# A change to a kernel

A Trainium2 kernel in raw Bass. Each change is traced through the code before it is run; then its result is given, and at the end why.

## The inputs

From the reference program:

~~~python
D_MODEL = 1024
BATCH = 1
SEQ = 256
DEPTH = 1
MEM_LEN = 256
D_MIX = D_MODEL
D_RWKV = D_MIX // 2
D_CONV = D_MIX - D_RWKV
RWKV_HEAD = 64
RWKV_HEADS = D_RWKV // RWKV_HEAD
CONV_WIDTH = 31
DECAY_LORA = 64
AAA_LORA = 64
MV_LORA = 32
GATE_LORA = 128
XA_HEADS = 4
XA_HEAD_DIM = D_MODEL // XA_HEADS
D_FF = -(-8 * D_MODEL // (3 * 256)) * 256
RMS_EPS = 1e-6
LN_EPS = 1e-5
GN_EPS = 64e-5
DECAY_SCALE = math.exp(-0.5)
N_RWKV_COLS = 3 * D_RWKV + DECAY_LORA + AAA_LORA + GATE_LORA
N_IN_FIRST = 2 * D_CONV + N_RWKV_COLS
N_IN_REST = N_IN_FIRST + MV_LORA
DEPTH_2 = 2
N_MIXERS = 2
N_A_LAYERS = (DEPTH_2 + N_MIXERS - 1) // N_MIXERS
N_B_LAYERS = DEPTH_2 // N_MIXERS
ATTN_HEAD_DIM = 128
ATTN_HEADS = D_MODEL // ATTN_HEAD_DIM
MOBA_BLOCK = 256
MOBA_TOPK = 3
Q_CHUNK = 128
ROPE_THETA = 10000.0
SSM_EXPAND = 2
SSM_D_INNER = SSM_EXPAND * D_MODEL
SSM_HEAD_DIM = 64
SSM_HEADS = SSM_D_INNER // SSM_HEAD_DIM
SSM_GROUPS = 8
SSM_HEADS_PER_GROUP = SSM_HEADS // SSM_GROUPS
def setup_inputs(seed=0):
    out = dict(first_inputs(seed))
    for name, value in second_inputs(seed + 1).items():
        if name != "x":
            out[name + "_2"] = value
    return out
def setup_inputs(seed=0):
    import zlib
    import numpy as np
    out = dict(_drawn_inputs(seed))
    spreads = {}
    factors = {'conv_ln_b': 3.551,
     'k_k': 7.281,
     'lnx_b': 4.956,
     'ffn1_norm_2': 3.38,
     'ffn2_norm_2': 3.835,
     'attn_q_norm_2': 8.0,
     'attn_k_norm_2': 8.0,
     'ssm_conv_b_2': 4.496,
     'ssm_norm_2': 8.103}
    for name, (base, spread) in spreads.items():
        noise = np.random.default_rng([zlib.crc32(name.encode()), seed]).standard_normal(out[name].shape)
        drawn = base * np.exp(spread * noise) if base else spread * noise
        out[name] = __import__('jax').numpy.asarray(drawn.astype(out[name].dtype))
    for name, factor in factors.items():
        out[name] = (out[name] * factor).astype(out[name].dtype)
    return out
~~~

## The kernel

This version passes the check below. Parts that the changes do not touch are left out, as marked.

~~~python
import math
from collections import namedtuple
from contextlib import ExitStack
import concourse.bass as bass
from concourse import mybir
F32 = mybir.dt.float32
F32R = mybir.dt.float32r
I32 = mybir.dt.int32
ALU = mybir.AluOpType
ACT = mybir.ActivationFunctionType
AX = mybir.AxisListType
P = 128
# ... lines 13 to 15 left out
KC = D // P
# ... lines 17 to 29 left out
FIRST = {}
_n = 0
for _name, _count in STREAM:
    FIRST[_name] = _n
# ... lines 34 to 40 left out
CCOLS = [("ident", 128), ("pair", 128), ("ones", 128), ("upper", 128), ("future", 128),
         ("s_lt_t", 64), ("s_le_t", 64), ("eye64", 64), ("off1T", 64), ("off", 384), ("inv_freq", 64), ("zeros", 64), ("rmask", 4), ("gsel", 8)]
# ... lines 43 to 51 left out
def build_program(nc, W, cols, rows, post_gains, consts, x_in, mem_in, pos_in, out):
    with ExitStack() as ctx:
# ... lines 54 to 60 left out
        h_hi = sb("h_hi", KC * T, F32R)[:].rearrange("p (c t) -> p c t", c=KC)
        h_lo = sb("h_lo", KC * T, F32R)[:].rearrange("p (c t) -> p c t", c=KC)
# ... lines 63 to 65 left out
        wdt_hi, wdt_lo = g_hi_t[:, 0:256], g_hi_t[:, 256:512]
        acs_hi, gsel = g_hi_t[0:64, 512:768], g_hi_t[0:64, 768:776]
        acs_mov = g_lo_t[0:64, :].rearrange("p (t r l) -> p t r l", t=TT, r=4)
# ... lines 69 to 82 left out
        ident_r, future_r = rounded[:, 0:P], rounded[:, P:2 * P]
        PS = ctx.enter_context(nc.psum_tensor("PS", [P, 8, 512], F32))
        def pc(name, i=0, n=1):
            at = PAT[name][0] + i
            return ptab[:, at:at + n]
# ... lines 88 to 162 left out
        bcT = region(o, 4096).rearrange("p (c t) -> p c t", c=16); o += 4096
# ... lines 164 to 171 left out
        LT = xn_t[:, 0:1024].rearrange("p (q r l) -> p q r l", q=2, r=4)
        Wd = xn_t[:, 1024:2048].rearrange("p (q r l) -> p q r l", q=2, r=4)
        xdt = region(o, 512).rearrange("p (q n) -> p q n", q=2); o += 512
        xdec = region(o, 512).rearrange("p (q n) -> p q n", q=2); o += 512
# ... lines 176 to 184 left out
        nacs, dec0, eacs = sm(64), sm(32), sm(32)
# ... lines 186 to 188 left out
        NAMES = ("half_done hi_ready lo_ready hT_hi g_mult g_hi_ready yf_ready yf_hi o_hi o_ready ysT_hi "
                 "conv1_ready rounded_ready warm_ready x_part y_first g_dx wdt_split dt_step acsT_step gain_loaded gain_read "
                 "params_loaded x_loaded mem_loaded pos_loaded out_stored dve_step ssq_ready ms_ready "
                 "std_ready xn_ready xT_ready hT_ready silu_ready act_ready yssq_ready yms_ready ystd_ready "
                 "pad_ready pin_ready glu_ready q_mixed lora_ready wa_done g_done decay_ready a_ready g_ready "
                 "kmT_ready vm_ready kkraw_ready kksq_ready kksum_done kkmax_step bonus_in bonus_sum_done "
                 "ab_ready tok_done tok_ready gram_done gram_ready invq_done invq_ready invx_done inv_ready "
# ... lines 196 to 202 stand in the diff
                 "g_yev ys_sq ys_ms ys_std ysn_ready ysT_done ysT_ready").split()
        S = namedtuple("Signals", NAMES)(*[sem(n) for n in NAMES])
        loaded = [sem(f"loaded{r}") for r in range(R)]
        def done(eng, name, slot, i=0):
            eng.wait_ge(S.half_done, LOOP * i + 2 * (FIRST[name] + slot) + 2)
# ... lines 208 to 215 left out
        def _(pool):
            tt = nc.gpsimd.tensor_tensor
            c16 = lambda ap: ap.rearrange("p (s t) -> p s t", s=16)
            for k in range(3):
# ... lines 220 to 223 left out
                pool.dma_start(post_gain[:], post_gains[k:k + 1, :].broadcast_to([P, D])).then_inc(S.gain_loaded, 16)
                if k == 0:
                    for n in range(7):
                        if n == 3:
                            pool.wait_ge(S.kkraw_ready, 1)
                            tt(tmp, kk, kk, ALU.mult).then_inc(S.kksq_ready, 1)
# ... lines 230 to 232 left out
                        tt(tshift.rearrange("p (c t) -> p c t", c=2), pin[:, n % 4, :, 0:T], pin[:, n % 4, :, 1:T + 1],
                            ALU.subtract).then_inc(S.diff_ready, 1)
                    pool.wait_ge(S.bonus_in, 1)
                    pool.wait_ge(S.scan_done, 1)
                    tt(c16(r_f), c16(r_f), Pc[:, :, 1:65], ALU.mult)
                    pool.wait_ge(S.invP_ready, 1)
                    tt(k_f, k_f, invP, ALU.mult).then_inc(S.rk_ready, 1)
                    pool.wait_ge(S.kk_used, 1)
                    tt(c16(kk), c16(kk), Pc[:, :, 0:64], ALU.mult).then_inc(S.rk_ready, 1)
                    pool.wait_ge(S.pin_ready, 11)
                    tt(glu, glu, usig, ALU.mult).then_inc(S.glu_ready, 1)
# ... lines 244 to 249 left out
            for q, src in enumerate((q_r, k_r)):
                s4 = src.rearrange("p (t h d) -> p t h d", t=TT, h=8)
                w2 = rt2.rearrange("p (t h d) -> p t h d", t=TT, h=8)
                pool.wait_ge(S.qk_normed, q + 1)
                if q:
                    pool.wait_ge(S.qk_roped, q)
                for t in range(TT):
                    sin = tr[:, 0, t, :].unsqueeze(1).broadcast_to([P, 8, 64])
                    tt(w2[:, t, :, 0:64], s4[:, t, :, 64:128], sin, ALU.mult)
                    last = tt(w2[:, t, :, 64:128], s4[:, t, :, 0:64], sin, ALU.mult)
                last.then_inc(S.sin_ready, 1)
            pool.wait_ge(S.rows_loaded, 16)
            pool.wait_ge(S.sT_ready, 10)
            pool.wait_ge(S.decay2_done, 2)
            r4 = lambda ap: ap.rearrange("p (r d) -> p r d", r=4)
            b4 = lambda ap: ap.unsqueeze(2).broadcast_to([P, 4, 64])
            def gate(n):
# ... lines 267 to 269 left out
                tt(y, y, z_s[:, t, g * 256:(g + 1) * 256], ALU.mult).then_inc(S.g_yev, 1)
            for n in range(2 * G):
                g, t = n // 2, n % 2
                b = n % 2
                gs = slice(g * 256, (g + 1) * 256)
                if n >= 2:
# ... lines 276 to 285 stand in the diff
                    .then_inc(S.g_dx, 1)
                if n >= 2:
                    gate(n - 2)
            gate(2 * G - 2)
            gate(2 * G - 1)
        @block.sync
        def _(sp):
            for t in range(TT):
                sp.dma_start(X[:, t, :], x_in[t * P:(t + 1) * P, :]).then_inc((S.x_loaded, S.x1_loaded)[t], 16)
# ... lines 295 to 310 left out
        def _(pe):
            mm = nc.tensor.matmul
# ... lines 313 to 323 left out
            def products(out, lhs, rhs, start, stop):
                mm(out, lhs[0], rhs[0], start=start, stop=False)
                mm(out, lhs[0], rhs[1], start=False, stop=False)
                return mm(out, lhs[1], rhs[0], start=False, stop=stop)
            def feat_half(n, bank, j, i=0, normed=None):
                pe.wait_ge(S.lo_ready, LOOP * i + n + 1)
                for c in range(KC):
# ... lines 331 to 333 left out
                    last = products(PS[:, bank, j * T:(j + 1) * T], (w_hi[:, n % H, cs], w_lo[:, n % H, cs]),
                                    (h_hi[:, c, :], h_lo[:, c, :]), c == 0, c == KC - 1)
# ... lines 336 to 339 left out
            def rows_half(n, hi, lo, bank, start, stop, i=0):
                pe.wait_ge(S.lo_ready, LOOP * i + n + 1)
                for t in range(TT):
                    ts = slice(t * P, (t + 1) * P)
                    for h in range(2):
                        hs = slice(h * 512, (h + 1) * 512)
# ... lines 346 to 352 stand in the diff
                    for j in range(2):
                        for h in hs_:
                            hs = slice(h * 512, (h + 1) * 512)
                            last = products(PS[:, bank + 2 * t + h, :], (his[j][:, ts], los[j][:, ts]),
                                            (w_hi[:, (n + j) % H, hs], w_lo[:, (n + j) % H, hs]), False, j == 1)
# ... lines 358 to 366 stand in the diff
                        pe.wait_ge(S.hT_ready, 8 * normed + j + 1)
                    if last_of_x and j == 2 * n - 2:
                        rows_last(2 * (FIRST[name] + first) + j, [h_hi[:, (j + q) % KC, :] for q in range(2)],
                                  [h_lo[:, (j + q) % KC, :] for q in range(2)], bank)
                        break
                    rows_half(2 * (FIRST[name] + first) + j, h_hi[:, j % KC, :], h_lo[:, j % KC, :], bank, j == 0,
                              j == 2 * n - 1)
            def ffn(f):
# ... lines 375 to 380 left out
                def down(b, i=0, ii=0):
                    pe.wait_ge(S.act_ready, ii * 2 + (NB * f + b + 1))
                    if b == NB - 1:
                        rows_last(ffn_half(f, "D", b), [g_hi[:, b % 2, j, :] for j in range(2)],
                                  [g_lo[:, b % 2, j, :] for j in range(2)], 0)
                        return
                    for j in range(2):
                        rows_half(ffn_half(f, "D", b) + j, g_hi[:, b % 2, j, :], g_lo[:, b % 2, j, :], 0,
# ... lines 389 to 399 left out
            def attention(a, src_q, src_k, src_v, dtiles, first, causal):
                for h in range(4):
                    for t in range(TT):
                        keys = P if causal and t == 0 else T
                        out_ = PS[:, h, t * T:t * T + keys]
                        if causal:
                            mm(PS[:, h, t * T + t * P:t * T + (t + 1) * P], future_r, ident_r, start=True, stop=False)
# ... lines 407 to 409 left out
                        for q, ks in enumerate(parts):
                            for j in range(dtiles):
                                c = (first + h) * dtiles + j
                                last = mm(PS[:, h, t * T + ks.start:t * T + ks.stop], src_q[:, c, t * P:(t + 1) * P],
# ... lines 414 to 426 left out
                def output(h):
                    pe.wait_ge(S.probT_ready, 4 * a + h + 1)
                    for j in range(dtiles):
                        c = (first + h) * dtiles + j
                        o_ = h * dtiles + j
                        at = o_ % 2 * T
                        for m in range(2):
                            t0 = m * P if causal else 0
                            last = mm(PS[:, o_ // 2, at + t0:at + T], src_v[:, m, c * P:(c + 1) * P],
# ... lines 436 to 443 left out
            pe.wait_ge(S.consts_loaded, 16)
            norm(0)
            pe.wait_ge(S.params_loaded, 16)
            for n in range(11):
# ... lines 448 to 450 left out
                if n == 2:
                    pe.wait_ge(S.lora_ready, 3)
                    for q, rows_ in enumerate((slice(0, 64), slice(64, 128))):
                        for c in range(4):
                            at = PAT["wa_up"][0] + c * P
                            last = mm(PS[:, 4 + 2 * q + c // 2, c % 2 * T:(c % 2 + 1) * T], ptab[rows_, at:at + P],
                                      Q[rows_, 12, :], start=True, stop=True)
                    last.then_inc(S.wa_done, 1)
                if n == 4:
                    pe.wait_ge(S.a_ready, 1)
                    for c in range(4):
                        last = mm(PS[:, 6 + c // 2, c % 2 * T:(c % 2 + 1) * T], pc("g_up", c * P, P), Q[:, 13, :],
# ... lines 463 to 465 left out
                    for c in range(2):
                        last = mm(PS[:, 4 + c, :], cn("pair"), tmp[:, c * 512:(c + 1) * 512], start=True, stop=True)
                    last.then_inc(S.kksum_done, 1)
                if n == 8:
                    pe.wait_ge(S.bonus_in, 1)
                    for c in range(2):
                        last = mm(PS[:, 4 + c, :], cn("pair"), tmpb[:, c * 512:(c + 1) * 512], start=True, stop=True)
# ... lines 473 to 494 left out
            def gram(bank, lhs, rhs, t, at=0):
                for h, ch, c, hp, cp, tok in chunks(t):
                    last = mm(PS[cp:cp + 64, bank + h % 2, at + c * 64:at + (c + 1) * 64],
# ... lines 498 to 500 left out
            def blockmul(bank, lhs, rhs, t):
                for h, ch, c, hp, cp, tok in chunks(t):
                    last = mm(PS[cp:cp + 64, bank, h * 64:(h + 1) * 64], lhs[cp:cp + 64, h * 64:(h + 1) * 64],
# ... lines 504 to 545 left out
            half = lambda g: slice(64 * (g % 2), 64 * (g % 2) + 64)
# ... lines 547 to 589 left out
            def rows_carried(g):
                t, cp = g // 2, 64 * (g % 2)
                for c, cs in enumerate(pairs):
                    last = mm(PS[cp:cp + 64, Y_BANK[g], cs], RT[:, t * 512 + c * P + cp:t * 512 + c * P + cp + 64],
# ... lines 594 to 634 left out
            def mixed_rows(js):
                for j in js:
                    pe.wait_ge(S.yf_ready, [1, 1, 1, 1, 2, 2, 3, 3][j])
                    rows_half(2 * FIRST["w_out"] + j, h_hi[:, j, :], h_lo[:, j, :], 0, j == 0, False)
# ... lines 639 to 648 left out
            rows_last(2 * FIRST["w_out"] + 6, [h_hi[:, j, :] for j in (6, 7)], [h_lo[:, j, :] for j in (6, 7)], 0)
# ... lines 650 to 657 left out
            rows_matrix("vm", 0)
# ... lines 659 to 666 left out
            rows_matrix("wo", 4, last_of_x=True)
# ... lines 668 to 672 left out
            rows_matrix("q", 0, normed=5)
            rows_matrix("k", 4)
            pe.wait_ge(S.qk_evac, 4)
            rows_matrix("v", 0)
# ... lines 677 to 695 left out
            rows_matrix("attn_o", 4, last_of_x=True)
# ... lines 697 to 701 left out
            for n in range(16):
# ... lines 703 to 706 left out
                if n == 0:
                    pe.wait_ge(S.wdt_split, 2)
                    for c in range(KC):
                        cs = slice(c * 32, (c + 1) * 32)
                        last = products(PS[0:32, 3, 0:T], (wdt_hi[:, cs], wdt_lo[:, cs]), (h_hi[:, c, :], h_lo[:, c, :]),
# ... lines 712 to 718 left out
                if n == 5:
                    pe.wait_ge(S.dt_step, 7)
                    for t in range(TT):
                        mm(PS[:, 2, t * 32:(t + 1) * 32], cn("upper"), dta[:, t, :], start=True, stop=True)
                    mm(PS[:, 2, 64:96], cn("ones"), dta[:, 0, :], start=True, stop=True).then_inc(S.acs_done, 1)
                    for t in range(TT):
                        last = mm(PS[0:64, 3, t * P:(t + 1) * P], dta2[:, t, :], cn("upper"), start=True, stop=True)
                    last.then_inc(S.acsT_step, 1)
            def to_tokens(ns):
                for n in ns:
                    if n < 4:
                        pe.wait_ge(S.xbc_ready, 32)
                    else:
                        pe.wait_ge(S.sT_ready, n - 3)
                    for q in range(4):
                        if n < 8:
                            src = xsT[:, n % 4 * 4 + q, n // 4 * P:(n // 4 + 1) * P]
                        else:
                            src = bcT[:, (n - 8) * 4 + q, 0:P]
                        last = nc.tensor.transpose(PS[:, 4 + n % 4, q * P:(q + 1) * P], src, ident)
                    last.then_inc(S.sT_done, 1)
            pe.wait_ge(S.acs_ready, 1)
            pe.wait_ge(S.acsT_step, 4)
# ... lines 742 to 750 stand in the diff
                g, t, b = n // 2, n % 2, n % 2
# ... lines 752 to 760 stand in the diff
                if t == 0:
                    pe.wait_ge(S.g_xdec, g + 1)
                    if g >= 1:
                        pe.wait_ge(S.g_stready, g)
                    mm(PS[:, 6, 0:256], Btok[:, g, :], xdec[:, g % 2, :], start=True, stop=True).then_inc(S.g_st, 1)
                else:
# ... lines 767 to 769 left out
                    mm(PS[:, 7, 0:256], bcT[:, 8 + g, P:T], stT[:, g % 2, :], start=True, stop=True)
                pe.wait_ge(S.g_w, n + 1)
                pe.wait_ge(S.g_xdt, n + 1)
                if n >= 2:
                    pe.wait_ge(S.g_sum, n - 1)
                for r in range(4):
                    last = mm(PS[:, 4 + b, r * 64:(r + 1) * 64], Wd[:, b, r, :], xdt[:, b, r * 64:(r + 1) * 64],
# ... lines 777 to 793 left out
            for n in range(8):
                pe.wait_ge(S.ysT_ready, 2 * n + 2)
                if n == 7:
                    rows_last(2 * (FIRST["ssm_out"] + n), [h_hi[:, j, :] for j in (6, 7)],
                              [h_lo[:, j, :] for j in (6, 7)], 4)
                    break
                for j in range(2):
                    c = (2 * n + j) % KC
                    rows_half(2 * (FIRST["ssm_out"] + n) + j, h_hi[:, c, :], h_lo[:, c, :], 4, n == 0 and j == 0, False)
# ... lines 803 to 807 left out
        def _(act):
            A = nc.scalar.activation
            cursor = [0]
            def split(last, i=0):
                while cursor[0] <= min(last, 2 * NSLOTS - 1):
                    n = cursor[0]
                    if n % 2 == 0:
                        act.wait_ge(loaded[n // 2 % R], i * (16 * LOOP // 2 // R) + 16 * (n // 2 // R + 1))
                    if n >= H:
                        act.wait_ge(S.half_done, LOOP * i + n - H + 1)
                    A(w_hi[:, n % H, :], raw[:, n % (2 * R), :], ACT.Copy).then_inc(S.hi_ready, 1)
                    cursor[0] += 1
            def when_done(name, slot):
                split(2 * (FIRST[name] + slot) + 4)
                done(act, name, slot)
            def warm_sqrt():
                A(warm, warm, ACT.Sqrt)
            def stats(k, src=X, parts=0):
# ... lines 826 to 829 left out
                A(xn[:, 0, :], src[:, 0, :], ACT.Square, accum_out=ssq[:, 0:1]).then_inc(S.ssq_own, 1)
                act.wait_ge(S.ssq_own, 2 * k + 1)
# ... lines 832 to 834 left out
                elif k == 0:
                    act.wait_ge(S.x1_loaded, 16)
# ... lines 837 to 839 left out
                A(xn[:, 1, 512:1024], src[:, 1, 512:1024], ACT.Square, accum_out=ssq[:, 2:3]).then_inc(S.ssq_own, 1)
                act.wait_ge(S.ssq_own, 2 * k + 2)
                act.wait_ge(S.ms_ready, k + 1)
                A(std[:, 1:2], ssq[:, 2:3], ACT.Sqrt, bias=ms[:, 1:2], scale=1.0 / D).then_inc(S.std_ready, 1)
            def to_h(k):
                for c in range(KC):
                    act.wait_ge(S.xT_ready, 4 * k + c // 2 + 1)
                    A(h_hi[:, c, :], PS[:, 4 + c // 2, c % 2 * T:(c % 2 + 1) * T], ACT.Copy, scale=pc("gain", 8 * k + c))\
# ... lines 848 to 853 left out
            def ysquare(k, bank, name, slot):
                act.wait_ge(S.y_first, k + 1)
# ... lines 856 to 859 left out
                act.wait_ge(S.y_half, k + 1)
                A(xn[:, 1, 0:512], PS[:, bank + 2, :], ACT.Square, accum_out=yssq[:, 1:2]).then_inc(S.yssq_ready, 1)
                done(act, name, slot)
# ... lines 863 to 866 left out
            def ffn(f):
                def silu(b, i=0, ii=0):
# ... lines 869 to 876 left out
                    A(g_hi[:, b % 2, :, :].rearrange("p j t -> p (j t)"), sg[:, b % 2, :], ACT.Copy)\
# ... lines 878 to 888 left out
            def attention(a, scale, causal):
                def exps(h):
                    act.wait_ge(S.nmax_ready, 4 * a + h + 1)
                    for t in range(TT):
                        keys, s = (P if causal and t == 0 else T), 2 * h + t
                        last = A(prob[:, s, 0:keys], PS[:, h, t * T:t * T + keys], ACT.Exp, bias=nmax[:, s:s + 1],
                                 scale=scale, accum_out=psum_[:, s:s + 1])
                    last.then_inc(S.exp_ready, 1)
                for h in range(4):
# ... lines 898 to 903 left out
                    for m, t0 in parts:
                        last = A(probT[:, h - 1, m, t0:T], PS[:, 3 + h, m * T + t0:(m + 1) * T], ACT.Copy)
                    last.then_inc(S.probT_ready, 1)
            act.dma_start(ctab[:], consts).then_inc(S.consts_loaded, 16)
            act.dma_start(ptab[:], cols).then_inc(S.params_loaded, 16)
            act.dma_start(rtab[:], rows.broadcast_to([P, NR_])).then_inc(S.rows_loaded, 16)
# ... lines 910 to 918 left out
            for n in range(11):
                when_done("w_in", n)
                if n < 7:
                    if n >= 4:
                        act.wait_ge(S.q_mixed, n - 3)
                    A(pin[:, n % 4, :, 1:T + 1], PS[:, n % 4, :].rearrange("p (c t) -> p c t", c=2), ACT.Copy)\
                        .then_inc(S.pin_ready, 1)
                elif n < 9:
                    A(glu[:, (n - 7) * 512:(n - 6) * 512], PS[:, n % 4, :], ACT.Copy).then_inc(S.pin_ready, 1)
# ... lines 928 to 933 left out
                if n == 2:
                    act.wait_ge(S.q_mixed, 3)
                    for c in range(4):
                        last = A(kk[:, c * T:(c + 1) * T], Q[:, 4 + c, :], ACT.Copy, scale=pc("k_k", c))
                    last.then_inc(S.kkraw_ready, 1)
                    act.wait_ge(S.wa_done, 1)
                    for c in range(4):
                        A(decay[:, c * T:(c + 1) * T], PS[:, 4 + c // 2, c % 2 * T:(c % 2 + 1) * T], ACT.Sigmoid,
                          bias=pc("w0", c))
                    for c in range(4):
                        last = A(a_f[:, c * T:(c + 1) * T], PS[:, 6 + c // 2, c % 2 * T:(c % 2 + 1) * T], ACT.Sigmoid,
                                 bias=pc("a0", c))
                    last.then_inc(S.a_ready, 1)
                    act.wait_ge(S.a_ready, 1)
                    A(invP, decay, ACT.Exp, scale=DECAY).then_inc(S.decay_ready, 1)
                    act.wait_ge(S.decay_ready, 1)
                    A(decay, decay, ACT.Exp, scale=-DECAY).then_inc(S.decay_ready, 1)
                if n == 4:
                    act.wait_ge(S.g_done, 1)
                    A(g_f, PS[:, 6:8, :].rearrange("p a b -> p (a b)"), ACT.Copy).then_inc(S.g_ready, 1)
# ... lines 954 to 958 left out
            for i, (bank, dst, t) in enumerate(((0, V_t, 0), (1, V_t, 1), (2, K_t, 0), (3, K_t, 1),
                                                (6, B_t, 0), (7, B_t, 1))):
                if i % 2 == 0:
                    A(dst[:, t, :], PS[:, bank, :], ACT.Copy).then_inc(S.tok_ready, 1)
            act.wait_ge(S.at_done, 1)
            for t in range(TT):
                A(A_t[:, t, :], PS[:, 4 + t, :], ACT.Copy).then_inc(S.at_ready, 1)
            act.wait_ge(S.trig_step, 1)
            A(trig, trig, ACT.Sin).then_inc(S.trig_step, 1)
            def diagonals(k):
# ... lines 969 to 972 left out
                for i, (c, back) in enumerate(TAP_GROUPS[k]):
                    last = A(diag[k % 2][:, i, :], ident, ACT.Copy, scale=pc("conv_w", (30 - back) * 4 + c))
# ... lines 975 to 978 left out
            for lv in range(5):
                for t in range(TT):
                    act.wait_ge(S.invq_done, 2 * lv + t + 1)
                    A(Qis[t], PS[:, 3 * t, :], ACT.Copy).then_inc(S.invq_ready, 1)
                    if t and lv < TT:
                        act.wait_ge(S.ru_done, lv + 1)
                        A(RU0[:, lv, :], PS[:, 6, :], ACT.Copy).then_inc(S.ru_ready, 1)
# ... lines 986 to 988 left out
            for c in (2, 3):
                last = A(conv[:, c * T:(c + 1) * T], PS[:, 7, (c - 2) * T:(c - 1) * T], ACT.Identity, bias=pc("conv_b", c))
            last.then_inc(S.conv_evac, 1)
            for t in range(TT):
                act.wait_ge(S.u_done, t + 1)
                A(U0[:, t, :], PS[:, t, :], ACT.Copy).then_inc(S.u_ready, 1)
            for g in range(NCK):
                t, cp = g // 2, 64 * (g % 2)
                act.wait_ge(S.yc_done, g + 1)
                A(Y[cp:cp + 64, t, :], PS[cp:cp + 64, [3, 7, 0, 1][g], :], ACT.Copy).then_inc(S.yc_ready, 1)
# ... lines 999 to 1001 left out
            for c in range(4):
                A(YF[:, c, :], PS[:, 6 + c // 2, c % 2 * T:(c % 2 + 1) * T], ACT.Silu, bias=pc("ln_b", c),
                  scale=pc("ln_g", c)).then_inc(S.convY_ready, 1)
            act.wait_ge(S.convY_ready, 4)
            A(h_hi[:, 0:4, :], YF[:, 0:4, :], ACT.Copy).then_inc(S.yf_hi, 1)
# ... lines 1007 to 1009 left out
            for n in range(2):
                cs = slice(4 + 2 * n, 6 + 2 * n)
                act.wait_ge(S.yT_ready, n + 1)
                A(h_hi[:, cs, :], YF[:, cs, :], ACT.Copy).then_inc(S.yf_hi, 1)
# ... lines 1014 to 1022 left out
            for n in range(4):
                when_done("km", n)
                A(kmT[:, 2 * n:2 * n + 2, :], PS[:, 4 + n % 2, :].rearrange("p (c t) -> p c t", c=2), ACT.Copy)\
# ... lines 1026 to 1028 left out
            when_done("vm", 3)
            for b in range(4):
                A(vm[:, b // 2, b % 2 * 512:(b % 2 + 1) * 512], PS[:, b, :], ACT.Copy).then_inc(S.vm_ready, 1)
            to_h(2)
            for n in range(4):
                when_done("wq", n)
                A(qT[:, 2 * n:2 * n + 2, :], PS[:, n, :].rearrange("p (c t) -> p c t", c=2), ACT.Copy)\
                    .then_inc(S.qT_ready, 1)
            attention(0, 1.0 / 16, False)
            def outputs(a, first, banks):
                for n in range(banks):
                    act.wait_ge(S.o_done, [0, 4, 6][a] + n + 1)
                    A(h_hi[:, first + 2 * n:first + 2 * n + 2, :], PS[:, n, :].rearrange("p (c t) -> p c t", c=2),
                      ACT.Copy).then_inc(S.o_hi, 1)
# ... lines 1043 to 1052 left out
            for q, (dst, bank) in enumerate(((q_r, 0), (k_r, 4))):
                when_done("qk"[q], 3)
                for b in range(4):
                    A(dst[:, b * 512:(b + 1) * 512], PS[:, bank + b, :], ACT.Copy).then_inc(S.qk_evac, 1)
# ... lines 1057 to 1060 left out
            when_done("v", 3)
            for b in range(4):
                A(v2[:, b // 2, b % 2 * 512:(b % 2 + 1) * 512], PS[:, b, :], ACT.Copy).then_inc(S.v_ready, 1)
            split(2 * FIRST["attn_o"] + 3)
            for q, dst in enumerate((qT, kT2)):
                act.wait_ge(S.qkT_done, q + 1)
                for n in range(4):
                    A(dst[:, 2 * n:2 * n + 2, :], PS[:, 4 + n, :].rearrange("p (c t) -> p c t", c=2), ACT.Copy)\
                        .then_inc(S.qkT_ready, 1)
            for half in range(2):
                attention(1 + half, 128 ** -0.5, True)
                outputs(1 + half, 4 * half, 2)
            warm_sqrt()
            split(2 * FIRST["attn_o"] + 9)
            norm(6, ("attn_o", 3))
            ffn(2)
# ... lines 1077 to 1082 stand in the diff
                A(dst, ctmp[:, c // 2 % 4, c % 2 * T:(c % 2 + 1) * T], ACT.Silu).then_inc(S.xbc_ready, 1)
            for n in range(16):
                when_done("xbc", n)
                if n >= 4:
                    act.wait_ge(S.xbc_ready, 2 * n - 6)
                for j in range(2):
                    c = 2 * n + j
# ... lines 1090 to 1096 stand in the diff
                    act.wait_ge(S.acsT_step, 1)
                    A(gsel, ctab[0:64, CAT["gsel"][0]:CAT["gsel"][0] + 8], ACT.Copy)
                    A(acs_hi, PS[0:64, 3, 0:T], ACT.Copy).then_inc(S.acsT_step, 1)
                if n == 2:
                    act.wait_ge(S.dt_step, 4)
                    act.wait_ge(S.rows_loaded, 16)
                    A(aexp, row("a_log"), ACT.Exp)
                    A(dte, dte, ACT.Exp, scale=-1.0).then_inc(S.dt_step, 1)
                    act.wait_ge(S.dt_step, 5)
                    A(dte, dte, ACT.Ln, bias=1.0).then_inc(S.dt_step, 1)
                if n:
                    conv_silu(2 * n - 2)
                    conv_silu(2 * n - 1)
# ... lines 1110 to 1117 stand in the diff
                for n in ns:
                    act.wait_ge(S.sT_done, n + 1)
                    if n < 8:
                        dst = xtok[:, n // 4, n % 4 * 512:(n % 4 + 1) * 512]
                    else:
                        dst = Btok[:, (n - 8) * 4:(n - 7) * 4, :].rearrange("p g n -> p (g n)")
# ... lines 1124 to 1132 stand in the diff
            def gated_square(n):
                g, t = n // 2, n % 2
                act.wait_ge(S.g_yev, n + 1)
# ... lines 1136 to 1139 left out
            for n in range(2 * G):
                g, t, b = n // 2, n % 2, n % 2
                act.wait_ge(S.g_cb, n + 1)
                if n >= 2:
# ... lines 1144 to 1150 stand in the diff
                    act.wait_ge(S.g_st, g + 1)
                    if g >= 2:
                        act.wait_ge(S.g_y, n - 2)
# ... lines 1154 to 1161 stand in the diff
            for n in range(2 * G - 3, 2 * G):
                gated_square(n)
            split(2 * FIRST["ssm_out"] + 3)
            for c in range(16):
# ... lines 1166 to 1169 left out
                if c >= KC:
                    split(2 * FIRST["ssm_out"] + c - KC + 4)
                    act.wait_ge(S.half_done, 2 * FIRST["ssm_out"] + c - KC + 1)
                A(h_hi[:, c % KC, :], PS[:, c // 2 % 4, c % 2 * T:(c % 2 + 1) * T], ACT.Copy,
                  scale=pc("ssm_norm", c)).then_inc(S.ysT_hi, 1)
            warm_sqrt()
            split(2 * FIRST["ssm_out"] + 17)
            norm(9, ("ssm_out", 7))
            ffn(4)
        @block.vector
        def _(dve):
# ... lines 1181 to 1187 left out
            def split(last, i=0):
                while cursor[0] <= min(last, 2 * NSLOTS - 1):
                    n = cursor[0]
                    dve.wait_ge(S.hi_ready, LOOP * i + n + 1)
                    v.tensor_tensor(w_lo[:, n % H, :], raw[:, n % (2 * R), :], w_hi[:, n % H, :].bitcast(F32),
                                    ALU.subtract).then_inc(S.lo_ready, 1)
                    cursor[0] += 1
            def when_done(name, slot):
                split(2 * (FIRST[name] + slot) + 4)
                done(dve, name, slot)
# ... lines 1198 to 1207 left out
            def to_h(k):
                for c in range(KC):
                    dve.wait_ge(S.hT_hi, 8 * k + c // 2 * 2 + 2)
                    v.scalar_tensor_tensor(h_lo[:, c, :], PS[:, 4 + c // 2, c % 2 * T:(c % 2 + 1) * T],
                                           pc("gain", 8 * k + c), h_hi[:, c, :].bitcast(F32), ALU.mult, ALU.subtract)\
# ... lines 1213 to 1238 left out
            def residual(bank, factor, name, slot):
# ... lines 1240 to 1243 left out
                dve.wait_ge(S.y_first, first_of_n + 1)
                v.scalar_tensor_tensor(X[:, 0, :], PS[:, bank:bank + 2, :].rearrange("p a b -> p (a b)"), factor, X[:, 0, :],
                                       ALU.mult, ALU.add).then_inc(S.x_part, 2)
                for h in range(2):
                    if h:
                        done(dve, name, slot)
                    else:
                        dve.wait_ge(S.y_half, first_of_n + 1)
# ... lines 1252 to 1254 left out
            def ffn(f):
                def hidden(b, i=0, ii=0):
# ... lines 1257 to 1264 left out
                    v.tensor_tensor(g_lo[:, b % 2, :, :].rearrange("p j t -> p (j t)"), sg[:, b % 2, :],
                                    g_hi[:, b % 2, :, :].rearrange("p j t -> p (j t)").bitcast(F32),
                                    ALU.subtract).then_inc(S.act_ready, 1)
# ... lines 1268 to 1316 left out
            v.tensor_copy(future_r, cn("future")).then_inc(S.rounded_ready, 1)
            v.memset(pin_r[:, 0:2056].rearrange("p (c t) -> p c t", c=8)[:, :, 0:1], 0.0).then_inc(S.pad_ready, 1)
            def shift(n):
                split(2 * n + 4)
                dve.wait_ge(S.diff_ready, 1 + n)
# ... lines 1322 to 1351 left out
            last.then_inc(S.scan_done, 1)
# ... lines 1353 to 1356 left out
            dve.wait_ge(S.scan_done, 1)
# ... lines 1358 to 1369 left out
            v.scalar_tensor_tensor(a_f, kk, -1.0, a_f, ALU.mult, ALU.mult).then_inc(S.kk_used, 1)
            dve.wait_ge(S.kk_used, 1)
# ... lines 1372 to 1435 left out
            for lv in range(5):
                for t in range(TT):
# ... lines 1438 to 1446 left out
                    if lv == 0 and t == 0:
                        for c in range(4):
                            cs = slice(c * T, (c + 1) * T)
                            v.tensor_scalar(bonus[:, cs], bonus[:, cs], pc("lnx_b", c), None, ALU.add)
# ... lines 1451 to 1456 left out
            def carry(g, bank):
                dve.wait_ge(S.gt_done, g)
                v.tensor_tensor(GT[:, g - 1, :, :], PS[:, bank, :].rearrange("p (c d) -> p c d", c=4),
                                cn("pair").unsqueeze(1).broadcast_to([P, 4, P]), ALU.mult).then_inc(S.gt_ready, 1)
# ... lines 1461 to 1480 left out
            b8h = lambda s_, t: s_[:, 8 * t:8 * t + 8].unsqueeze(2).broadcast_to([P, 8, 64])
            def head_stats(t):
# ... lines 1483 to 1486 left out
                step(v.tensor_tensor(y8(t), y8(t), b8h(ymean, t), ALU.subtract))
# ... lines 1488 to 1500 left out
            for t in range(TT):
                v.tensor_scalar(tmp[:, t * 512:(t + 1) * 512], PS[:, 4 + t, :], bag[:, 2 * t:2 * t + 1],
                                crstd[:, t:t + 1], ALU.subtract, ALU.mult).then_inc(S.cn_ready, 1)
            def yf_low(n):
                cs = [slice(0, 4), slice(4, 6), slice(6, 8)][n]
                dve.wait_ge(S.yf_hi, n + 1)
                v.tensor_tensor(h_lo[:, cs, :], YF[:, cs, :], h_hi[:, cs, :].bitcast(F32), ALU.subtract)\
# ... lines 1508 to 1516 left out
            for n in range(2):
                dve.wait_ge(S.ynT_done, n + 1)
                for c in (2 * n, 2 * n + 1):
                    last = v.scalar_tensor_tensor(YF[:, 4 + c, :], PS[:, 4 + n, c % 2 * T:(c % 2 + 1) * T], pc("lnx_g", c),
# ... lines 1521 to 1532 left out
            when_done("km", 0)
            stats(2)
            when_done("vm", 3)
            to_h(2)
            when_done("wq", 3)
            def outputs(a, first, banks):
                for n in range(banks):
                    dve.wait_ge(S.o_hi, [0, 4, 6][a] + n + 1)
                    cs = slice(first + 2 * n, first + 2 * n + 2)
                    v.tensor_tensor(h_lo[:, cs, :], PS[:, n, :].rearrange("p (c t) -> p c t", c=2),
                                    h_hi[:, cs, :].bitcast(F32), ALU.subtract).then_inc(S.o_ready, 1)
# ... lines 1544 to 1554 left out
            dve.wait_ge(S.rows_loaded, 16)
            norm(5, ("ffn1", 32))
            hd = lambda ap: ap.rearrange("p (s d) -> p s d", s=16)
            for q in range(2):
                when_done("qk"[q], 3)
# ... lines 1560 to 1563 left out
            for q, (src, gain) in enumerate(((q_r, "q_gain"), (k_r, "k_gain"))):
# ... lines 1565 to 1568 left out
                step(v.tensor_tensor(hd(src), hd(src), qkr[:, qs].unsqueeze(2).broadcast_to([P, 16, 128]), ALU.mult))
                v.tensor_tensor(hd(src), hd(src), row(gain).unsqueeze(1).broadcast_to([P, 16, 128]), ALU.mult)\
                    .then_inc(S.qk_normed, 1)
                dve.wait_ge(S.qk_normed, q + 1)
                s4 = src.rearrange("p (t h d) -> p t h d", t=TT, h=8)
                w1 = rt1.rearrange("p (t h d) -> p t h d", t=TT, h=8)
                for t in range(TT):
                    cos = tr[:, 1, t, :].unsqueeze(1).broadcast_to([P, 8, 64])
# ... lines 1577 to 1580 left out
                dve.wait_ge(S.sin_ready, q + 1)
                hs_ = lambda ap, a: hd(ap)[:, :, a:a + 64]
                v.tensor_tensor(hs_(src, 0), hs_(rt1, 0), hs_(rt2, 0), ALU.subtract)
# ... lines 1584 to 1591 left out
            ffn(2)
            residual(0, 0.5, "ffn2", 32)
            norm(7, ("ffn2", 32))
# ... lines 1595 to 1604 stand in the diff
                        last = v.tensor_tensor(dt_[:, t * 32:(t + 1) * 32], PS[:, t, 0:32], row("dt_bias"), ALU.add)
                    step(last)
                    step(v.tensor_scalar(dte, dt_, -1.0, None, ALU.mult))
# ... lines 1608 to 1618 left out
                if c == 14:
                    dve.wait_ge(S.acs_done, 1)
                    step(v.tensor_scalar(nacs, PS[:, 2, 0:64], -1.0, None, ALU.mult))
                    v.tensor_tensor(dec0, nacs[:, 0:32], PS[:, 2, 64:96], ALU.add).then_inc(S.acs_ready, 1)
                if c == 18:
                    dve.wait_ge(S.acsT_step, 2)
                    v.tensor_copy(acs_parts[0:32, :], acs_hi[0:32, :].bitcast(F32))
                    step(v.tensor_tensor(acs_parts[32:64, :], PS[32:64, 3, 0:T], acs_hi[32:64, :].bitcast(F32),
                                         ALU.subtract))
                    for t in range(TT):
                        v.tensor_tensor(acs_mov[:, t, :, :],
                                        acs_parts[:, t * P:(t + 1) * P].unsqueeze(1).broadcast_to([64, 4, P]),
                                        ctab[0:64, CAT["rmask"][0]:CAT["rmask"][0] + 4].unsqueeze(2)
                                        .broadcast_to([64, 4, P]), ALU.mult).then_inc(S.acsT_step, 1)
                if c % 2 == 0:
                    when_done("xbc", c // 2)
                dve.wait_ge(S.conv1_ready, c // 2 * 2 + 2)
                ps = PS[:, 4 + c // 2 % 4, c % 2 * T:(c % 2 + 1) * T]
                dst = ctmp[:, c // 2 % 4, c % 2 * T:(c % 2 + 1) * T]
                for back in (1, 2):
                    step(v.scalar_tensor_tensor(dst[:, back:T], ps[:, 0:T - back], pc("sconv_w", (3 - back) * 32 + c),
# ... lines 1640 to 1646 stand in the diff
            b4 = lambda ap: ap.unsqueeze(2).broadcast_to([P, 4, 64])
            def finish(n):
                g, t, b = n // 2, n % 2, n % 2
# ... lines 1650 to 1654 left out
                if t:
                    step(last)
                    step(v.tensor_tensor(r4(dx[:, b, :]), r4(PS[:, 7, 0:256]), b4(eacs[:, 4 * g:4 * g + 4]), ALU.mult))
                    last = v.tensor_tensor(y, y, dx[:, b, :], ALU.add)
                last.then_inc(S.g_sum, 1)
            def group_means(half):
                dve.wait_ge(S.ys_sq, G * (half + 1))
                ms_ = ysms[:, G * half:G * (half + 1)]
                v.tensor_scalar(ms_, ms_, 1.0 / 256, 1e-6, ALU.mult, ALU.add).then_inc(S.ys_ms, 1)
            def group_scales(half):
                dve.wait_ge(S.ys_std, half + 1)
                step(v.reciprocal(ysr[:, G * half:G * (half + 1)], ysstd[:, G * half:G * (half + 1)]))
                for n in range(G * half, G * (half + 1)):
                    y = y_s[:, n % 2, n // 2 * 256:(n // 2 + 1) * 256]
                    v.tensor_scalar(y, y, ysr[:, n:n + 1], None, ALU.mult).then_inc(S.ysn_ready, 1)
            for n in range(2 * G):
                b = n % 2
# ... lines 1672 to 1683 stand in the diff
                    group_scales(0)
            finish(2 * G - 1)
            split(2 * FIRST["ssm_out"] + 3)
            for c in range(16):
# ... lines 1688 to 1690 left out
                if c >= KC:
                    split(2 * FIRST["ssm_out"] + c - KC + 4)
                dve.wait_ge(S.ysT_hi, c // 2 * 2 + 2)
                v.scalar_tensor_tensor(h_lo[:, c % KC, :], PS[:, c // 2 % 4, c % 2 * T:(c % 2 + 1) * T],
                                       pc("ssm_norm", c), h_hi[:, c % KC, :].bitcast(F32), ALU.mult, ALU.subtract)\
                    .then_inc(S.ysT_ready, 1)
            residual(4, 1.0, "ssm_out", 7)
            norm(9, ("ssm_out", 7))
            ffn(4)
            residual(0, 0.5, "ffn4", 32)
def constants():
# ... lines 1702 to 1722 left out
    put("gsel", (head // 4 == np.arange(8)[None, :]) & (np.arange(P)[:, None] < 64))
    put("inv_freq", np.broadcast_to(np.float32(10000.0) ** (-np.arange(64, dtype=np.float32) / np.float32(64)), (P, 64)))
    return c
def kernel(**inputs):
# ... lines 1727 to 1748 left out
    parts = {"w_in": feat(w_in), "km": feat(wkv[:, :D]), "vm": rows(wkv[:, D:]), "w_out": rows(a["w_out"][0]),
# ... lines 1750 to 1753 left out
             "z": np.concatenate([rows(win2[:, :1024]), rows(win2[:, 1024:2048])]), "ssm_out": rows(a["ssm_w_out_2"][0]), "ffn4": ffn2(2, 1)}
# ... lines 1755 to 1763 left out
    values = {"gain": col(np.concatenate(gains)), "ssm_norm": col(a["ssm_norm_2"][0]), "mu": col(a["mu_first"]),
# ... lines 1765 to 1768 left out
              "sconv_b": col(a["ssm_conv_b_2"][0]), "wa_up": wa, "g_up": a["g_up"][0], "w_dt": wdt}
# ... lines 1770 to 1783 left out
~~~

## The check

Each version is built for the chip and then run in the instruction-level simulator with its race detector on. The run must end, and the outputs must be finite and agree with the reference within bounds. A version can fail by a data race, a semaphore race, a deadlock, NaN or inf, wrong values, a read of memory that it has not written, or a refusal by the build. The simulator fills memory that was never written with NaN and refuses most reads of bytes that still belong to an earlier tile. The race detector takes semaphore waits and drains, with what follows from them, as order. Queue order serves between TensorE's matmuls and transposes, except in the row-tile case below; on another engine it does not order a compute instruction's write after an earlier compute instruction's read, whatever the distance. It also counts as data races, when nothing orders them, two engines on one PSUM bank and 32-partition quadrant, reads included; two matmuls from different row tiles of one tiling mode into one bank and quadrant; and two Pool instructions in which different Q7 cores both read or both write the same 16 partitions, the cores being counted from each operand's start partition. A wait on an engine's compute instruction covers its earlier compute instructions. Most reads of SBUF or PSUM bytes last written under another tensor's name are refused, padding included.

## Change 1, to the kernel above

~~~diff
--- before.py
+++ after.py
@@ -196,7 +196,7 @@
                  "at_done at_ready ru_done ru_ready u_done u_ready xa_done xa_ready gt_done gt_ready rt_done rt_ready z_done z_ready yc_done yc_ready ynvar_step  "
                  "yn_ready ynT_done yT_ready conv_ready convT_done cvar_step  cn_ready cnT_done "
                  "convY_ready score_done nmax_ready exp_ready prob_ready probT_done probT_ready o_done qT_ready "
-                 "x1_loaded ssq_own y_half consts_loaded sin_ready qk_normed  rows_loaded diff_ready kk_used scan_done "
+                 "x1_loaded ssq_own y_half z_part consts_loaded sin_ready qk_normed  rows_loaded diff_ready kk_used scan_done "
                  "invP_ready rk_ready g_sum qk_evac qk_sq qk_ms qk_std qk_roped qkT_done qkT_ready v_ready "
                  "trig_step        acs_done acs_ready decay2_done "
                  "diag_ready conv_mm conv_evac conv4_ready xbc_ready z_ready2 sT_done sT_ready g_cb g_lt g_w g_y g_st g_stready g_xdt g_xdec "
@@ -276,10 +276,6 @@
                     pool.wait_ge(S.g_y, n - 1)
                 tt(r4(xdt[:, b, :]), r4(xtok[:, t, gs]), b4(dt_[:, t * 32 + 4 * g:t * 32 + 4 * g + 4]), ALU.mult)\
                     .then_inc(S.g_xdt, 1)
-                if t == 0:
-                    pool.wait_ge(S.g_xdt, n + 1)
-                    tt(r4(xdec[:, g % 2, :]), r4(xdt[:, b, :]), b4(dec0[:, 4 * g:4 * g + 4]), ALU.mult)\
-                        .then_inc(S.g_xdec, 1)
                 if n >= 2:
                     pool.wait_ge(S.g_sum, n - 1)
                 tt(r4(dx[:, b, :]), r4(xtok[:, t, gs]), b4(row("d_skip")[:, 4 * g:4 * g + 4]), ALU.mult)\
@@ -346,7 +342,7 @@
                         last = products(PS[:, bank + 2 * t + h, :], (hi[:, ts], lo[:, ts]),
                                         (w_hi[:, n % H, hs], w_lo[:, n % H, hs]), start, stop)
                 last.then_inc(S.half_done, 1)
-            def rows_last(n, his, los, bank):
+            def rows_last(n, his, los, bank, first=S.y_first, half=S.y_half):
                 pe.wait_ge(S.lo_ready, n + 2)
                 for t, hs_ in ((0, (0, 1)), (1, (0,)), (1, (1,))):
                     ts = slice(t * P, (t + 1) * P)
@@ -358,9 +354,9 @@
                         if t and hs_ == (1,):
                             last.then_inc(S.half_done, 1)
                     if t == 0:
-                        last.then_inc(S.y_first, 1)
+                        last.then_inc(first, 1)
                     elif hs_ == (0,):
-                        last.then_inc(S.y_half, 1)
+                        last.then_inc(half, 1)
             def rows_matrix(name, bank, n=4, first=0, normed=None, last_of_x=False):
                 for j in range(2 * n):
                     if normed is not None:
@@ -742,9 +738,13 @@
             rows_matrix("z", 0)
             to_tokens(range(4))
             pe.wait_ge(S.z_ready2, 4)
-            rows_matrix("z", 0, first=4)
-            to_tokens(range(4, 10))
-            pe.wait_ge(S.z_ready2, 8)
+            z_half = 2 * (FIRST["z"] + 4)
+            for j in range(6):
+                rows_half(z_half + j, h_hi[:, j, :], h_lo[:, j, :], 0, j == 0, False)
+                if j == 3:
+                    to_tokens(range(4, 8))
+            to_tokens(range(8, 10))
+            rows_last(z_half + 6, [h_hi[:, j, :] for j in (6, 7)], [h_lo[:, j, :] for j in (6, 7)], 0, S.z_part, S.z_part)
             pe.wait_ge(S.sT_ready, 10)
             pe.wait_ge(S.acsT_step, 4)
             def front(n):
@@ -752,9 +752,11 @@
                 if n >= 2:
                     pe.wait_ge(S.g_lt, n - 1)
                     pe.wait_ge(S.g_w, n - 1)
-                mm(PS[:, b, :], ident_r, future_r.unsqueeze(1).broadcast_to([P, 4, P]), start=True, stop=False)
-                mm(PS[:, b, :], gsel[:, g:g + 1].broadcast_to([64, P]), acs_mov[:, t, :, :], start=False, stop=True)
-                mm(PS[:, 2 + b, 0:P], bcT[:, g, t * P:(t + 1) * P], bcT[:, 8 + g, t * P:(t + 1) * P],
+                if n < 2:
+                    pe.wait_ge(S.z_ready2, 6 + 2 * n)
+                mm(PS[:, 2 * b, :], ident_r, future_r.unsqueeze(1).broadcast_to([P, 4, P]), start=True, stop=False)
+                mm(PS[:, 2 * b, :], gsel[:, g:g + 1].broadcast_to([64, P]), acs_mov[:, t, :, :], start=False, stop=True)
+                mm(PS[:, 2 * b + 1, 0:P], bcT[:, g, t * P:(t + 1) * P], bcT[:, 8 + g, t * P:(t + 1) * P],
                    start=True, stop=True).then_inc(S.g_cb, 1)
             def back(n):
                 g, t, b = n // 2, n % 2, n % 2
@@ -1077,6 +1079,7 @@
             norm(7, ("ffn2", 32))
             ffn(3)
             norm(8, ("ffn3", 32))
+            A(wdt_hi, pc("w_dt", 0, 256), ACT.Copy).then_inc(S.wdt_split, 1)
             def conv_silu(c):
                 act.wait_ge(S.conv4_ready, c + 1)
                 dst = (xsT if c < 16 else bcT)[:, c % 16, :]
@@ -1090,7 +1093,6 @@
                     A(ctmp[:, n % 4, j * T:(j + 1) * T], PS[:, 4 + n % 4, j * T:(j + 1) * T], ACT.Identity,
                       bias=pc("sconv_b", c), scale=pc("sconv_w", 3 * 32 + c)).then_inc(S.conv1_ready, 1)
                 if n == 0:
-                    A(wdt_hi, pc("w_dt", 0, 256), ACT.Copy).then_inc(S.wdt_split, 1)
                     act.wait_ge(S.dt_step, 1)
                     A(dtT, PS[0:32, 3, 0:T], ACT.Copy).then_inc(S.dt_step, 1)
                 if n == 6:
@@ -1110,8 +1112,16 @@
             conv_silu(30)
             conv_silu(31)
             def z_gate(half):
-                when_done("z", 4 * half + 3)
+                if half:
+                    split(2 * (FIRST["z"] + 7) + 3)
+                    act.wait_ge(S.z_part, 1)
+                else:
+                    when_done("z", 3)
                 for b in range(4):
+                    if half and b == 2:
+                        act.wait_ge(S.z_part, 2)
+                    if half and b == 3:
+                        done(act, "z", 7)
                     at = half * 1024 + b % 2 * 512
                     A(z_s[:, b // 2, at:at + 512], PS[:, b, :], ACT.Silu).then_inc(S.z_ready2, 1)
             def tokens_in(ns):
@@ -1124,9 +1134,9 @@
                     A(dst, PS[:, 4 + n % 4, :], ACT.Copy).then_inc(S.sT_ready, 1)
             z_gate(0)
             tokens_in(range(4))
-            z_gate(1)
             act.wait_ge(S.acsT_step, 4)
             tokens_in(range(4, 10))
+            z_gate(1)
             act.wait_ge(S.acs_ready, 1)
             A(dec0, dec0, ACT.Exp).then_inc(S.decay2_done, 1)
             A(eacs, nacs[:, 32:64], ACT.Exp, scale=-1.0).then_inc(S.decay2_done, 1)
@@ -1144,7 +1154,7 @@
                     act.wait_ge(S.g_w, n - 1)
                 for r in range(4):
                     h = 4 * g + r
-                    last = A(LT[:, b, r, :], PS[:, b, r * P:(r + 1) * P], ACT.Exp,
+                    last = A(LT[:, b, r, :], PS[:, 2 * b, r * P:(r + 1) * P], ACT.Exp,
                              bias=nacs[:, t * 32 + h:t * 32 + h + 1])
                 last.then_inc(S.g_lt, 1)
                 if t == 0:
@@ -1154,8 +1164,8 @@
                     A(stT[:, g % 2, :], PS[:, 6, 0:256], ACT.Copy).then_inc(S.g_stready, 1)
                 if n >= 3:
                     gated_square(n - 3)
-                if n in (2, 4, 6, 8):
-                    split(2 * FIRST["ssm_out"] + n // 2 - 1)
+                if n in (4, 8):
+                    split(2 * FIRST["ssm_out"] + n // 4 + 1)
                 if n == G + 3:
                     act.wait_ge(S.ys_ms, 1)
                     A(ysstd[:, 0:G], ysms[:, 0:G], ACT.Sqrt).then_inc(S.ys_std, 1)
@@ -1595,10 +1605,9 @@
             ffn(3)
             residual(0, 0.5, "ffn3", 32)
             norm(8, ("ffn3", 32))
+            dve.wait_ge(S.wdt_split, 1)
+            v.tensor_tensor(wdt_lo, pc("w_dt", 0, 256), wdt_hi.bitcast(F32), ALU.subtract).then_inc(S.wdt_split, 1)
             for c in range(32):
-                if c == 2:
-                    dve.wait_ge(S.wdt_split, 1)
-                    v.tensor_tensor(wdt_lo, pc("w_dt", 0, 256), wdt_hi.bitcast(F32), ALU.subtract).then_inc(S.wdt_split, 1)
                 if c == 4:
                     dve.wait_ge(S.dt_step, 3)
                     for t in range(TT):
@@ -1640,7 +1649,7 @@
                                                 dst[:, back:T], ALU.mult, ALU.add))
                 v.scalar_tensor_tensor(dst[:, 3:T], ps[:, 0:T - 3], pc("sconv_w", c), dst[:, 3:T], ALU.mult,
                                        ALU.add).then_inc(S.conv4_ready, 1)
-            split(2 * (FIRST["z"] + 8) - 1)
+            split(2 * (FIRST["z"] + 8) + 1)
             dve.wait_ge(S.sT_ready, 10)
             dve.wait_ge(S.decay2_done, 2)
             r4 = lambda ap: ap.rearrange("p (r d) -> p r d", r=4)
@@ -1672,12 +1681,16 @@
                 if n >= 2:
                     dve.wait_ge(S.g_y, n - 1)
                 dve.wait_ge(S.g_lt, n + 1)
-                v.tensor_tensor(Wd[:, b, :, :], LT[:, b, :, :], PS[:, 2 + b, 0:P].unsqueeze(1).broadcast_to([P, 4, P]),
+                if b == 0:
+                    dve.wait_ge(S.g_xdt, n + 1)
+                    v.tensor_tensor(r4(xdec[:, n // 2 % 2, :]), r4(xdt[:, b, :]),
+                                    b4(dec0[:, 2 * n:2 * n + 4]), ALU.mult).then_inc(S.g_xdec, 1)
+                v.tensor_tensor(Wd[:, b, :, :], LT[:, b, :, :], PS[:, 2 * b + 1, 0:P].unsqueeze(1).broadcast_to([P, 4, P]),
                                 ALU.mult).then_inc(S.g_w, 1)
                 if n >= 1:
                     finish(n - 1)
-                if n in (2, 4, 6, 8):
-                    split(2 * FIRST["ssm_out"] + n // 2 - 1)
+                if n in (4, 8):
+                    split(2 * FIRST["ssm_out"] + n // 4 + 1)
                 if n == G + 3:
                     group_means(0)
                 if n == G + 4:
~~~

### Trace

1. Hunks in order.
   - Names: semaphore `z_part` is added.
   - Pool: the `xdec` multiply with its `g_xdt` self-wait and `g_xdec` increment leaves.
   - `rows_last`: parameters `first`, `half`, defaulting to `S.y_first`, `S.y_half`.
   - PE z: the second `rows_matrix("z", ...)` becomes six `rows_half` calls, `to_tokens(4..7)` after j = 3, `to_tokens(8..9)`, then `rows_last` on `z_part`; the `z_ready2` 8 wait goes.
   - PE `front`: banks b and 2 + b become 2b and 2b + 1, with `z_ready2` waits for n < 2.
   - ACT: the `wdt_hi` copy moves ahead of the conv loop.
   - ACT `z_gate(1)`: split bound and waits change, and it moves behind `tokens_in(4..9)`.
   - ACT main loop: `LT` reads bank 2b; splits at n = 4, 8.
   - DVE: `wdt_lo` moves up; the split runs two halves further; DVE now writes `xdec`; `Wd` reads bank 2b + 1; splits at n = 4, 8.

2. `z_part`. `rows_last` gives `last.then_inc(first, 1)` after t = 0 (banks 0, 1) and `last.then_inc(half, 1)` after t = 1, h = 0 (bank 2); both are `z_part` here. The Trainium skill's TensorE page says matmuls complete in program order, so value 1 means banks 0 and 1, value 2 adds bank 2, and `done(act, "z", 7)` covers bank 3. ACT reads b = 0, 1 after value 1, b = 2 after 2, b = 3 after `done`. The counts agree.

3. Halves of the second z matrix. With F = `FIRST["z"]`, `z_half` = 2F + 8. The loop uses halves 2F + 8 to 2F + 13 with chunks 0 to 5, and `rows_last` uses 2F + 14 and 2F + 15 with chunks 6 and 7. Only j = 0 starts the group. `rows_last` increments `half_done` for each of its two halves at h = 1, so the count reaches 2F + 16, as `done` for slot 7 asks. The values are the same sum.

4. Does every half have its split before PE needs it? `rows_half` opens with `pe.wait_ge(S.lo_ready, LOOP * i + n + 1)`, i = 0. So j = 0 needs `lo_ready` 2F + 9, j = 1 needs 2F + 10, j = 2 needs 2F + 11, j = 3 needs 2F + 12. DVE increments `lo_ready` once per half index, after `dve.wait_ge(S.hi_ready, LOOP * i + n + 1)`. So index 2F + 11 needs ACT's copy of index 2F + 11 first.

5. How far has ACT split by then? `z_gate(0)` runs `when_done("z", 3)`, which is `split(2 * (FIRST[name] + slot) + 4)` = `split(2F + 10)`. The loop `while cursor[0] <= min(last, ...)` takes index 2F + 10 as its last and leaves the cursor at 2F + 11. The previous split call, `when_done("xbc", 15)`, has bound 2·`FIRST["xbc"]` + 34. The STREAM table is left out, but `xbc` has 16 slots and PE consumes it directly before z, so in order of use that is 2F + 2, below 2F + 10. Thus `hi_ready` stands at 2F + 11 after `z_gate(0)`.

6. What does ACT do next? The new order is `z_gate(0)`, `tokens_in(range(4))`, `act.wait_ge(S.acsT_step, 4)`, `tokens_in(range(4, 10))`, `z_gate(1)`. Counting the lines of `tokens_in` (its `def`, the loop, the `sT_done` wait, the choice of `dst`, and the final copy) leaves no gap in the numbering, so it holds no split. The next split is in `z_gate(1)`: `split(2 * (FIRST["z"] + 7) + 3)` = 2F + 17. Before it ACT must pass `act.wait_ge(S.sT_done, n + 1)` for n = 4, that is `sT_done` 5.

7. Who raises `sT_done` to 5? `to_tokens(range(4))` gives 4 after the first z matrix. The fifth comes from `to_tokens(range(4, 8))`, called under `if j == 3:` after `rows_half(z_half + j, ...)` for j = 3. PE issues in order, and that `rows_half` starts with the wait on `lo_ready` 2F + 12.

8. Can anything else meet that wait? `lo_ready` has one printed source, DVE's `split`, in which each index waits for `hi_ready`; `hi_ready` has one, ACT's `split`. DVE's `split(2 * (FIRST["z"] + 8) + 1)` runs ahead to index 2F + 10 and then waits for `hi_ready` 2F + 12, while ACT has given 2F + 11. The cycle is closed: PE at j = 3 waits for DVE's low half 2F + 11; DVE waits for ACT's high half 2F + 11; ACT waits at `tokens_in` n = 4 for `sT_done` 5; PE raises that only after j = 3. Timing plays no part.

9. Was the old order free of this? Formerly `z_gate(1)` came before the later tokens, and `when_done("z", 7)` split to 2F + 18 while PE ran the whole matrix; `to_tokens(4..9)` followed. ACT did not depend on a transpose in the middle of the matrix. The move created the dependence.

10. Could something fail earlier? The only earlier alterations are the `wdt` moves. ACT writes `wdt_hi` = `g_hi_t[:, 0:256]` after `norm(8, ("ffn3", 32))`; `to_h` waits for `xT_ready`, which puts PE's reads of `g_hi` behind it if `norm` calls it; `norm`'s body is left out. DVE writes `wdt_lo` after `wdt_split` 1 and after its own residual of ffn3. PE reads both after `wdt_split` 2. Semaphore values 1 and 2 come in a forced order.

11. The rest, briefly. The new bank map puts `front(0)` on banks 0, 1 and `front(1)` on 2, 3; `z_ready2` 6 and 8 say ACT has read those banks. `xdec` on DVE is in SBUF, with `dec0[:, 2 * n:2 * n + 4]` equal to 4g at t = 0, and `g_xdt` n + 1 covers its source. `xdec[:, g % 2]` is reused two groups on, after `g_y` n - 1, whose PE work follows the `g_st` matmul of the older group. None of these is reached.

12. Weighing: the cycle of steps 4 to 8 is certain on every schedule and lies before all of the changed scan loop. The forecast is a deadlock at the second z matrix, half j = 3.

Verdict before the run: it deadlocks (chance of passing: 3 in 100).

### Result

The version deadlocked.

~~~text
DeadlockException: Deadlock detected!
simulate(): machine quiescent with 54 timeline(s) still parked — deadlock:
  core 0 I-10124: parked on SemWait { wait: SyncWait { sync_type: semaphore, id: 232, ant_name: Some("sT_done"), wait_mode: sem_ge_imm, wait_value: Some(5), wait_reg: None }, receive_overhead_ns: 8 }
  core 0 I-107: parked on SemWait { wait: SyncWait { sync_type: semaphore, id: 233, ant_name: Some("sT_ready"), wait_mode: sem_ge_imm, wait_value: Some(10), wait_reg: None }, receive_overhead_ns: 8 }
  core 0 I-12480: parked on SemWait { wait: SyncWait { sync_type: semaphore, id: 101, ant_name: Some("hi_ready"), wait_mode: sem_ge_imm, wait_value: Some(402), wait_reg: None }, receive_overhead_ns: 7 }
[cut]
~~~

## Trying a fix

Steps 4 to 8 found this. The printed part of the message parks one timeline on `sT_done` 5, ACT's token wait, and another on `hi_ready` 402, DVE's wait for half 2F + 11. ACT must split through 2F + 13 before `tokens_in(range(4, 10))`, since transposes 8 and 9 follow j = 5.

~~~diff
--- before.py
+++ after.py
@@ -1136,4 +1136,5 @@
             tokens_in(range(4))
             act.wait_ge(S.acsT_step, 4)
+            split(2 * (FIRST["z"] + 6) + 1)
             tokens_in(range(4, 10))
             z_gate(1)
~~~

The added bound is 2F + 13, enough for j = 0 to 5. Its ring waits need only earlier matrix halves, which PE can finish without new tokens, so both transpose groups become reachable. `z_gate(1)` then splits the remaining halves before waiting on `z_part`. The main risk is a second fault in the moved token writes or the scan loop, where left-out lines hide storage overlaps; the printed waits there look complete. Chance of passing: 86 in 100.

The patched version passed the check.

The pass confirms that ACT's copies through 2F + 13 open both transpose groups; the patched version was not run on a chip. The patch cures the fault and keeps the change whole, but ACT's token copies 4 to 9 now stand behind three more splits. By the same reasoning, splitting through 2F + 11 first and the rest before token 8 should also serve, but that was not run. The forecast's ring waits rest on H and R, whose values are left out, and on SP's loads, which are left out too. Reading `hi_ready` 402 as the wait for half 2F + 11 takes F as 195, which the left-out STREAM table would have to confirm; PE's wait on `lo_ready` is not in the printed part of the message. The `xdec`, bank and `wdt` hunks were not tested alone.

## Why change 1 failed

The rule comes from the code: an engine runs its stream in order, so a wait may not precede, in the same stream, an increment that it indirectly needs. Before the change, ACT's `z_gate(1)` stood ahead of the later tokens, and its `when_done("z", 7)` split up to 2F + 18 with no transpose in between. A chip would hang too, since the semaphore waits themselves can never be satisfied.

The trace in hindsight. Steps 4 to 8 decided it. One slip, without effect: step 10, "The only earlier alterations are the `wdt` moves": `rows_last`, called earlier, was also altered, though its defaults keep the old semaphores. Step 5 rested on the left-out STREAM table, and the `norm` part of step 10 on a left-out body. The result settles that the cycle at the second z matrix is real. The `front` banks and DVE's `xdec` write of step 11 were not reached in the failing run, but the patched version contains both and passed the simulator.

To carry over. When a consumer's block is moved ahead of the call that also prepares later operands, check how far the preparation has run by then, and whether the producer it waits for needs the next operand first.
